# A change to a kernel

A Trainium2 kernel in Tile. Each change is traced through the code before it is run; then its result is given, and at the end why.

## The inputs

From the reference program:

~~~python
D_MODEL = 1024
BATCH = 1
SEQ = 256
DEPTH = 2
N_MIXERS = 2
EPS = 1e-6
LRU_WIDTH = 1280
LRU_BLOCKS = 10
LRU_BLOCK_W = LRU_WIDTH // LRU_BLOCKS
LRU_CONV = 4
LRU_C = 8.0
N_HEADS = 16
HEAD_DIM = 64
N_KV = 4
GROUP = N_HEADS // N_KV
N_BRANCH = 3
CMP_BLOCK = 32
CMP_STRIDE = 16
CMP_HIDDEN = 256
SEL_BLOCK = 64
N_SELECT = 8
WINDOW = 512
Q_BLOCK = 64
FORCED_BONUS = 1e4
NEG = -1e30
Q_COLS = N_HEADS * HEAD_DIM
KV_COLS = 2 * N_KV * HEAD_DIM
NSA_IN = Q_COLS + N_BRANCH * KV_COLS + N_BRANCH * N_HEADS
D_FF = 3072
FFN_CONV = 3
GRID_W = 64
CTX_LEN = 256
CONV_W = 512
CONV_K = 31
NA_HEADS = 8
NA_W = NA_HEADS * HEAD_DIM
NA_KH_MAX = 8
NA_KW = 16
NA_QCW = 16
NA_KCW = 32
NA_NCB = GRID_W // NA_QCW
GQA_Q_HEADS = 8
GQA_KV_HEADS = 2
GQA_Q_W = GQA_Q_HEADS * HEAD_DIM
GQA_KV_W = GQA_KV_HEADS * HEAD_DIM
Q_BLOCK_2 = 128
FFN_HIDDEN = ((8 * D_MODEL + 767) // 768) * 256
ROPE_THETA = 10000.0
NEG_2 = -1e30
IN_WIDTH = sum(IN_SPLITS)
_drawn_inputs = setup_inputs
def setup_inputs(seed=0):
    out = dict(first_inputs(seed))
    for name, value in second_inputs(seed + 1).items():
        if name != "x":
            out[name + "_2"] = value
    return out
def setup_inputs(seed=0):
    import zlib
    import numpy as np
    out = dict(_drawn_inputs(seed))
    spreads = {}
    factors = {'lru_gate_b': 3.116,
     'nsa_cmp_b1': 8.0,
     'ffn_conv_b': 3.666,
     'b_mod_2': 4.288,
     'norm1_g_2': 6.2,
     'norm2_g_2': 2.696,
     'conv_b_2': 8.0,
     'conv_ln_g_2': 6.082,
     'conv_ln_b_2': 8.0,
     'na_rpb_2': 8.0,
     'q_norm_g_2': 8.0,
     'k_norm_g_2': 8.0}
    for name, (base, spread) in spreads.items():
        noise = np.random.default_rng([zlib.crc32(name.encode()), seed]).standard_normal(out[name].shape)
        drawn = base * np.exp(spread * noise) if base else spread * noise
        out[name] = __import__('jax').numpy.asarray(drawn.astype(out[name].dtype))
    for name, factor in factors.items():
        out[name] = (out[name] * factor).astype(out[name].dtype)
    return out
~~~

## The kernel

This version passes the check below. Parts that the changes do not touch are left out, as marked.

~~~python
import numpy as np
import concourse.bass as bass
import concourse.tile as tile
from concourse import mybir
F32 = mybir.dt.float32
F32R = mybir.dt.float32r
AF = mybir.ActivationFunctionType
ALU = mybir.AluOpType
PSUM = bass.MemoryType.PSUM
EPS = 1e-6
NEG = -1e30
T = 256
NH = 16
SLOPES = [2.0 ** (-8.0 * (i + 1) / NH) for i in range(NH)]
VEC = {}
_n = 0
for _name, _c in (
    ("lru_g", 8), ("lru_cw", 40), ("lru_cb", 10), ("lru_gb", 20), ("lru_a", 10),
    ("nsa_g", 8), ("cmp_pos", 32), ("ffn_g", 16), ("ffn_cw", 144), ("ffn_cb", 48),
    ("fin_g", 8), ("b_mod", 96), ("n1_g", 16), ("n2_g", 16), ("cw", 248), ("cb", 8),
    ("ln_g", 8), ("ln_b", 8), ("qn", 2), ("kn", 2), ("fin2_g", 8),
):
    VEC[_name] = (_n, _c)
    _n += _c
NV = _n
CST = {}
# ... lines 27 to 31 left out
NC_ = _n
def head_order():
    return [((2 * p + hf) * 4 + r) for p in range(2) for r in range(4) for hf in range(2)]
def constants():
    c = np.zeros((128, NC_), np.float32)
    def put(name, a):
        o, n = CST[name]
        c[:, o:o + n] = np.asarray(a, np.float32).reshape(128, n)
# ... lines 40 to 49 left out
    put("slp", np.tile(np.array([SLOPES[h] for h in head_order()], np.float32), (128, 1)))
# ... lines 51 to 65 left out
    tt = np.arange(256)
# ... lines 67 to 81 left out
def out_pieces(w, groups):
    out, k = [], 0
    for n in groups:
        out.append(w[128 * k:128 * (k + n)].reshape(n, 128, n, 1024 // n).transpose(2, 1, 0, 3).reshape(n, 128, 1024))
        k += n
    return np.concatenate(out)
def mtiles(w, tiles):
    cols = np.concatenate(tiles)
    return w[:, cols].reshape(8, 128, len(tiles), 128).transpose(2, 1, 0, 3).reshape(len(tiles), 128, 1024)
def tcols(start, n):
    return [np.arange(start + 128 * i, start + 128 * i + 128) for i in range(n)]
def wide(w, cols):
    return w[:, cols].reshape(8, 128, len(cols)).transpose(1, 0, 2).reshape(128, -1)
# ... lines 95 to 98 left out
    def xt(x):
        return np.ascontiguousarray(x.reshape(T, 8, 128).transpose(2, 1, 0))
# ... lines 101 to 104 left out
    def put(name, a):
        o, n = VEC[name]
        vec[:, o:o + n] = np.asarray(a).reshape(n, 128).T
# ... lines 108 to 138 left out
    def kvc(br, kv):
        return 1024 + br * 512 + kv * 256
# ... lines 141 to 171 left out
        tiles = tcols(gk_, 1)
# ... lines 173 to 192 left out
def build(tc, A, out, stop=99):
# ... lines 194 to 196 left out
    copy = nc.scalar.copy
    mm = nc.tensor.matmul
    tt = nc.vector.tensor_tensor
    stt = nc.vector.scalar_tensor_tensor
    ts = nc.vector.tensor_scalar
    AX = mybir.AxisListType.X
    def pool(name, bufs=1, side="left", **kw):
        return tc.tile_pool(name=name, bufs=bufs, side=side, reuse_waits="tile", **kw)
    with ExitStack() as es:
        cp = es.enter_context(pool("cp"))
        wp = es.enter_context(pool("wp"))
        sp = es.enter_context(pool("sp"))
        x = cp.tile([128, 8, T], F32, name="x")
        vec = cp.tile([128, NV], F32, name="vec")
        cst = cp.tile([128, NC_], F32, name="cst")
# ... lines 212 to 214 left out
        def late_loads():
            nc.sync.dma_start(cst, A["cst"])
            nc.sync.dma_start(vec[:, VEC["nsa_g"][0]:NV], A["vec"][:, VEC["nsa_g"][0]:NV])
        def V(name, i, n=1):
            o = VEC[name][0] + i
            return vec[:, o:o + n]
        def C(name, a=0, b=None):
            o, n = CST[name]
            return cst[:, o + a:o + (n if b is None else b)]
        ident = C("ident")
        one2 = C("ones")
        epst = cp.tile([128, 1], F32, name="epst")
        nc.vector.memset(epst, EPS)
        mods = [[cp.tile([128, 48], F32, name=f"mod{l}{s}") for s in range(2)] for l in range(2)]
        extra, wturn = [], [0]
        def wtile(ap, w=1024):
            raw = wp.tile([128, 1024], F32, name="raw", tag="raw", bufs=3)
            nc.sync.dma_start(raw[:, :w], ap)
            i = wturn[0] % (3 + len(extra))
            wturn[0] += 1
            pl = wp if i < 3 else extra[i - 3]
            nb = 3 if i < 3 else extra.count(pl)
            h = pl.tile([128, 1024], F32R, name="wh", tag="wh", bufs=nb)
            l = pl.tile([128, 1024], F32R, name="wl", tag="wl", bufs=nb)
            copy(h[:, :w], raw[:, :w])
            tt(l[:, :w], raw[:, :w], h[:, :w].bitcast(F32), op=ALU.subtract)
            return h[:, :w], l[:, :w]
        def mview(ch, k):
            return [c.rearrange("p (k c) -> p k c", k=k) for c in ch]
        def mtile(ap):
            return mview(wtile(ap), 8)
        def mm3(ps, w, xx, start, stop):
            mm(ps, w[0], xx[0], start=start, stop=False, skip_group_check=True)
            mm(ps, w[0], xx[1], start=False, stop=False, skip_group_check=True)
            return mm(ps, w[1], xx[0], start=False, stop=stop, skip_group_check=True)
        def mm3_halves(pss, ws, xs, first=True):
            for j, (a, b) in enumerate(((0, 0), (0, 1), (1, 0))):
                for hf in range(2):
                    r = slice(hf * 64, hf * 64 + 64)
                    inst = mm(pss[hf], ws[a][r], xs[b][r], start=first and j == 0, stop=j == 2, skip_group_check=True)
            return inst
        def proj(ps, ch, xs, n=slice(0, T), first=True):
            for k in range(8):
                last = mm3(ps, [c[:, k] for c in ch], [a[:, k, n] for a in xs], first and k == 0, k == 7)
            return last
        def bc(ap, n):
            return ap.unsqueeze(1).to_broadcast([ap.shape[0], n, ap.shape[1]])
        def v2(ps):
            return ps.rearrange("p (a t) -> p a t", a=2)
        def rsqrt_small(pl, src, n, scale, nm):
            r = pl.tile([128, n], F32, name=nm, bufs=2)
            v = pl.tile([128, n], F32, name=nm + "v", bufs=2)
            t = pl.tile([128, n], F32, name=nm + "t", bufs=2)
            act(r, src, AF.Sqrt, scale=scale, bias=epst)
            ts(v, src, scale, EPS, op0=ALU.mult, op1=ALU.add)
            nc.vector.reciprocal(r, r)
            tt(t, r, r, op=ALU.mult)
            tt(t, t, v, op=ALU.mult)
            ts(t, t, -0.5, 1.5, op0=ALU.mult, op1=ALU.add)
            tt(r, r, t, op=ALU.mult)
            return r
        def col_sums(ps, o, src, first, last, ncols=T):
            for t in range(ncols // 128):
                mm(ps[:, o + 2 * t:o + 2 * t + 2], src[:, 128 * t:128 * t + 128], one2, start=first and t == 0,
                   stop=last, skip_group_check=True)
        def spread(ps, r, c0, ntok, first=True):
            for t in range(ntok):
                last = mm(ps[:, 128 * t:128 * t + 128], r[:, c0 + 2 * t:c0 + 2 * t + 1].to_broadcast([128, 128]), ident,
                          start=first and t == 0, stop=True, skip_group_check=True)
            return last
        def behind(inst):
            return ExitStack() if inst is None else tc.issue_after(inst.ins)
# ... lines 287 to 290 left out
        def mm_ps(nm="mm"):
            return pmm.tile([128, 512], F32, name=nm, tag="mm", bufs=3)
        def ac_ps(nm="ac"):
            return pmm.tile([128, 512], F32, name=nm, tag="ac", bufs=4)
        xgh = p1.tile([128, 8, T], F32R, name="xgh")
        xgl = p1.tile([128, 8, T], F32R, name="xgl")
        xs = (xgh, xgl)
        class Norm:
            def __init__(self, gname, gi):
                self.g, self.gi = gname, gi
                self.ps = mm_ps("nps")
            def pair(self, i):
# ... lines 303 to 306 left out
                if i == 0:
                    self.acc = p1.tile([128, 2, T], F32, name="sqa2")
                    act(self.acc, x[:, 0:2], AF.Square)
                    return
                sq = sp.tile([128, 2, T], F32, name="sq", bufs=2)
# ... lines 312 to 316 left out
            def finish(self, inst):
                with tc.issue_after(inst.ins):
                    for k in range(2):
                        col_sums(self.ps, 0, self.acc[:, k], k == 0, False)
                        col_sums(self.ps, 0, self.sq[:, k], False, k == 1)
                self.tok = rsqrt_small(sp, self.ps[:, 0:4], 4, 1.0 / 1024, "rt")
                spread(self.ps[:, 256:512], self.tok, 0, 2)
                self.rstd = sp.tile([128, T], F32, name="rstd", bufs=2)
                copy(self.rstd, self.ps[:, 256:512])
        def out_mm(acc, w, y, m, first, last):
            return mm3(acc[m // 2][:, (m % 2) * T:(m % 2) * T + T], [c[:, m * 128:m * 128 + 128] for c in w], y,
                first and m % 2 == 0, last)
        def out_proj(acc, ws, ys, first, last, on_pair=None):
            if not last:
                for w, y, f in zip(ws, ys, (first, False)):
# ... lines 332 to 341 left out
        def out_acc():
            return [ac_ps(f"oacc{i}") for i in range(4)]
        def finish(t=None):
            nc.sync.dma_start(out, x if t is None else t)
        def fold_gains(l, s):
            mv = mods[l][s]
            stt(mv[:, 8:16], mv[:, 8:16], 1.0, V("n1_g", 8 * l, 8), op0=ALU.add, op1=ALU.mult)
            if (l, s) != (1, 1):
                stt(mv[:, 32:40], mv[:, 32:40], 1.0, V("n2_g", 8 * l, 8), op0=ALU.add, op1=ALU.mult)
        def modulation():
            ct = p1.tile([128, 8, 2], F32, name="ct")
            nc.sync.dma_start(ct, A["cT"])
            cs = p1.tile([128, 8, 32], F32, name="cs")
            nc.gpsimd.memset(cs, 0.0)
            th = p1.tile([128, 8, 2], F32, name="cth")
# ... lines 357 to 359 left out
            def steps(l):
                for g in range(3):
                    ps = pmm.tile([128, 512], F32, name="gm", tag="gm", bufs=1)
                    for k in range(8):
                        w = p1.tile([128, 2048], F32, name="gw_", bufs=2)
# ... lines 365 to 369 left out
                    gs = p1.tile([128, 512], F32, name="gs", bufs=1)
                    copy(gs, ps)
                    pt = pmm.tile([128, 512], F32, name="gm", tag="gm", bufs=1)
# ... lines 373 to 381 left out
        GEMV = (6, 0, 0, 8, 8)
        with pool("lru") as lp:
# ... lines 384 to 388 left out
            hgb = lp.tile([128, 20], F32, name="hgb")
            ts(hgb, V("lru_gb", 0, 20), 0.5, None, op0=ALU.mult)
            z1 = lp.tile([128, 10], F32, name="z1")
            z2 = lp.tile([128, 10], F32, name="z2")
            z3 = lp.tile([128, 10], F32, name="z3")
            sp4 = lp.tile([128, 10], F32, name="sp4")
# ... lines 395 to 410 left out
            for i in range(2):
                xp = lp.tile([128, 2, 260], F32, name=f"xp{i}")
                nc.vector.memset(xp[:, :, 0:4], 0.0)
                xps.append(xp)
            xc = lp.tile([128, 10, T], F32, name="xc")
            tr = lp.tile([128, 10, T], F32, name="tr")
            ti = lp.tile([128, 10, T], F32, name="ti")
            aa = lp.tile([128, 10, T], F32, name="aa")
            yb = lp.tile([128, 10, T], F32, name="yb")
            def split2(src):
                h = lp.tile([128, 2, T], F32R, name="s2h", bufs=2)
                l = lp.tile([128, 2, T], F32R, name="s2l", bufs=2)
                copy(h, src)
                tt(l, src, h.bitcast(F32), op=ALU.subtract)
                return h, l
            def gate_w(i):
                n = 1024 if i < 2 else 512
                raw = wp.tile([128, 1024], F32, name="raw", tag="raw", bufs=3)
                nc.sync.dma_start(raw[:, :n], A["lru_gw"][:, 1024 * i:1024 * i + n])
                h = lp.tile([128, 1024], F32R, name="gwh", bufs=2)
                l = lp.tile([128, 1024], F32R, name="gwl", bufs=2)
                copy(h[:, :n], raw[:, :n])
                tt(l[:, :n], raw[:, :n], h[:, :n].bitcast(F32), op=ALU.subtract)
                return [c.rearrange("p (n g d) -> p n g d", n=4, g=2) for c in (h, l)]
# ... lines 435 to 496 left out
        def modulate(n):
            for _ in range(n):
                next(gemv, None)
        with tc.high_priority(offset=-100000):
# ... lines 501 to 503 left out
        def conv_ffn(l, nm, next_norm, middle=iter(())):
            with pool(f"ffn{l}") as fp:
                apads = []
                for i in range(2):
                    ap = fp.tile([128, 2, 258], F32, name=f"apad{i}")
# ... lines 509 to 512 left out
                for j in range(13):
                    cur = None
                    if j < 12:
# ... lines 516 to 526 left out
                        cv = fp.tile([128, 2, T], F32, name="cv", bufs=2)
# ... lines 528 to 537 left out
                        fh = fp.tile([128, 2, T], F32R, name="fh", bufs=2)
                        fl = fp.tile([128, 2, T], F32R, name="fl", bufs=2)
# ... lines 540 to 552 left out
        nm = conv_ffn(0, nm, lambda: Norm("nsa_g", 0))
# ... lines 554 to 556 left out
        with pool("nsa") as np_, ExitStack() as ph:
            px = ph.enter_context(pool("nsx"))
            hrtok = np_.tile([128, 4], F32, name="hrtok")
            w2 = np_.tile([128, 256], F32, name="w2")
            b1t = np_.tile([1, 512], F32, name="b1t")
            on64 = np_.tile([1, 64], F32, name="on64")
# ... lines 563 to 565 left out
            kzh = np_.tile([128, 2, 2, T], F32R, name="kzh")
            kzl = np_.tile([128, 2, 2, T], F32R, name="kzl")
            kcz = np_.tile([128, 2, 32], F32, name="kcz")
            nc.gpsimd.memset(kcz, 0.0)
            blk = px.tile([128, 2, 16, 64], F32, name="blk")
            nc.gpsimd.memset(blk, 0.0)
            hz = px.tile([128, 2, 2, 4, 32], F32, name="hz")
            nc.gpsimd.memset(hz, 0.0)
            def in_pair(t0):
                ps = mm_ps()
                for i in range(2):
                    last = proj(ps[:, i * T:i * T + T], mtile(A["nsa_in"][t0 + i]), xs, first=i == 0)
                    if t0 + i == 0:
                        nm.finish(last)
                        ts(hrtok, nm.tok, 0.5, None, op0=ALU.mult)
                return ps
            for kv in range(2):
                ps = in_pair(2 * kv)
                st = px.tile([128, 2, T], F32, name="st", bufs=2)
                tt(st, v2(ps), bc(nm.rstd, 2), op=ALU.mult)
                bk = px.tile([128, 2, 2, T], F32, name=f"bk{kv}")
# ... lines 587 to 597 left out
            def compress_part(q):
                w1 = []
                for kv in range(2):
                    raw = px.tile([128, 1024], F32, name="w1r", bufs=3)
                    nc.sync.dma_start(raw, A["cmp_w1"][kv, q])
                    w1.append(raw.rearrange("p (j c) -> p j c", j=4))
                for j in range(4):
                    for kv in range(2):
                        mm(ph_ps[kv * 64:kv * 64 + 64, 0:T], blk[:, kv, 4 * q + j], w1[kv][:, j],
                           start=q == 0 and j == 0, stop=False, skip_group_check=True)
            def keys(br):
                ps = in_pair(4 + 2 * br)
                kf = px.tile([128, 2, T], F32, name="kf")
                tt(kf, v2(ps), bc(nm.rstd, 2), op=ALU.mult)
                copy(kzh[:, :, br], kf)
                tt(kzl[:, :, br], kf, kzh[:, :, br].bitcast(F32), op=ALU.subtract)
            vs = np_.tile([128, 2, 2, T], F32, name="vs")
            gts = np_.tile([128, 2, 48], F32, name="gts")
# ... lines 616 to 629 left out
            qf = np_.tile([128, 8, T], F32, name="qf")
            qh = np_.tile([128, 8, T], F32R, name="qh")
            ql = np_.tile([128, 8, T], F32R, name="ql")
            def queries(j):
                query_parts(j, in_pair(8 + 2 * j))
            def query_parts(j, ps):
                for i in range(2):
                    m = 2 * j + i
                    stt(qf[:, m], ps[:, i * T:i * T + T], C("qsc", m, m + 1), nm.rstd, op0=ALU.mult, op1=ALU.mult)
                s = slice(2 * j, 2 * j + 2)
                copy(qh[:, s], qf[:, s])
                tt(ql[:, s], qf[:, s], qh[:, s].bitcast(F32), op=ALU.subtract)
            keys(0)
            compress_part(0)
# ... lines 644 to 652 left out
            hid = px.tile([128, T], F32, name="hid")
# ... lines 654 to 657 left out
            ht = px.tile([128, 2, 64], F32, name="ht")
# ... lines 659 to 672 left out
            vc = np_.tile([128, 2, 64], F32, name="vc")
            pvc = ac_ps("pvc")
            for p in range(2):
                for i in range(2):
                    mm(pvc[:, p * 64:p * 64 + 64], hz[:, i, p].rearrange("p a b -> p (a b)"),
                       w2[:, 128 + i * 64:192 + i * 64], start=i == 0, stop=i == 1)
            copy(vc, pvc[:, 0:128].rearrange("p (a b) -> p a b", a=2))
            values(0)
            values(1)
# ... lines 682 to 684 left out
            pcz = pa_.tile([128, 2, 2, 8, 32], F32, name="pcz")
            nc.gpsimd.memset(pcz, 0.0)
            pct = pa_.tile([128, 4, T], F32, name="pct")
            def cmp_attention(p):
                hs = slice(8 * p, 8 * p + 8)
                for q in range(2):
# ... lines 691 to 694 left out
                    sc = pa_.tile([128, 8, 16], F32, name="sc", bufs=2)
# ... lines 696 to 698 left out
                    mx = pa_.tile([128, 8], F32, name="cmx", bufs=2)
                    nc.vector.tensor_reduce(mx, sc, axis=AX, op=ALU.max)
                    tt(sc, sc, mx.unsqueeze(2).to_broadcast([128, 8, 16]), op=ALU.subtract)
                    act(sc, sc, AF.Exp)
                    nc.vector.tensor_reduce(mx, sc, axis=AX, op=ALU.add)
# ... lines 704 to 707 left out
            def cmp_transpose(p):
                for q in range(2):
                    ptc = ac_ps("ptc")
                    for i in range(2):
                        nc.tensor.transpose(ptc[:, 128 * i:128 * i + 128],
                                            pcz[:, q, p, 4 * i:4 * i + 4].rearrange("p a b -> p (a b)"), ident)
                    copy(pct[:, 2 * p:2 * p + 2, q * 128:q * 128 + 128], ptc[:, 0:256].rearrange("p (a b) -> p a b", a=2))
            dist = C("dist")
            qs = (qh, ql)
            def scores(i):
                p = i // 4
                p0 = pa_.tile([128, 2, 2, 128], F32, name="p0", bufs=3)
                p1_ = pa_.tile([128, 2, 2, T], F32, name="p1", bufs=3)
                mx = pa_.tile([128, 2, 2, 2], F32, name="mx", bufs=3)
                ls = pa_.tile([128, 2, 2, 2], F32, name="ls", bufs=3)
# ... lines 723 to 750 left out
            def flip(p0, p1_):
                pta = pa_.tile([128, 2, 2, T], F32, name="pta", bufs=2)
                ptb = pa_.tile([128, 2, 2, 128], F32, name="ptb", bufs=2)
                tb = ac_ps("tb")
                for hf in range(2):
                    ta = ac_ps("ta")
                    for br in range(2):
                        nc.tensor.transpose(ta[:, br * T:br * T + 128], p0[:, hf, br], ident)
                        nc.tensor.transpose(ta[:, br * T + 128:br * T + T], p1_[:, hf, br, 0:128], ident)
                        nc.tensor.transpose(tb[:, hf * 256 + br * 128:hf * 256 + br * 128 + 128],
                                            p1_[:, hf, br, 128:256], ident)
                    copy(pta[:, hf], v2(ta))
                copy(ptb, tb.rearrange("p (a b t) -> p a b t", a=2, b=2))
                return pta, ptb
            def outputs(i, pta, ptb):
# ... lines 766 to 774 left out
                for hf in range(2):
                    r0 = 32 * (2 * (i % 2) + hf)
                    mm(po[hf * 64:hf * 64 + 64, 0:T], vc[r0:r0 + 32, p], pct[r0:r0 + 32, i // 2],
                       start=False, stop=True, skip_group_check=True)
                copy(qh[:, i], po[:, 0:T])
                tt(ql[:, i], po[:, 0:T], qh[:, i].bitcast(F32), op=ALU.subtract)
            def others():
                for j in (2, 3):
                    ps = pmm.tile([128, 512], F32, name="gm", tag="gm", bufs=1)
# ... lines 784 to 792 left out
                for m in range(4):
                    po = pmm.tile([128, 512], F32, name="gm", tag="gm", bufs=1)
# ... lines 795 to 829 left out
        hh = bb.tile([128, 8, 512], F32R, name="hh")
        hl = bb.tile([128, 8, 512], F32R, name="hl")
        hs = (hh, hl)
        def norm_mod(src, r, l, s, which, gain=None):
            sh, sc = (0, 8) if which == 1 else (24, 32)
            n = slice(s * T, s * T + T)
            mv = mods[l][s]
            gain = mv[:, sc:sc + 8] if gain is None else gain
            for k in range(8):
                t = sp.tile([128, T], F32, name="nt", bufs=2)
                stt(t, src[:, k], gain[:, k:k + 1], r, op0=ALU.mult, op1=ALU.mult)
                act(hh[:, k, n], t, AF.Identity, bias=mv[:, sh + k:sh + k + 1])
                stt(hl[:, k, n], t, mv[:, sh + k:sh + k + 1], hh[:, k, n].bitcast(F32), op0=ALU.add, op1=ALU.subtract)
        class Stats:
            def __init__(self, src):
                self.src = src
                self.acc = sp.tile([128, T], F32, name="sqa", bufs=2)
            def tile(self, k):
                if k == 0:
                    act(self.acc, self.src[:, 0], AF.Square)
                    return
                sq = sp.tile([128, 2, T], F32, name="sq", bufs=2)[:, 0]
                act(sq, self.src[:, k], AF.Square)
                (nc.gpsimd if k < 7 else nc.vector).tensor_tensor(self.acc, self.acc, sq, op=ALU.add)
                if k == 1:
                    act(sp.tile([128, 1], F32, name="pre"), self.src[:, 0, 0:1], AF.Sqrt, scale=0.0, bias=epst)
            def finish(self, inst):
                self.sums(inst)
                return self.spread_out(None)
            def sums(self, inst, alloc=None):
                self.ps = (alloc or ac_ps)("sps")
                with behind(inst):
                    col_sums(self.ps, 0, self.acc, True, True)
                self.r = rsqrt_small(sp, self.ps[:, 0:4], 4, 1.0 / 1024, "rt")
            def spread_out(self, inst):
                with behind(inst):
                    self.spread = spread(self.ps[:, 256:512], self.r, 0, 2)
                return self.ps[:, 256:512]
        class FinalNorm:
            def __init__(self):
                self.ps = mm_ps("fps")
            def pair(self, i):
                for k in (2 * i, 2 * i + 1):
                    g = V("fin_g", k)
                    if k == 0:
                        self.acc = p1.tile([128, 2, T], F32, name="sqa2")
                    sq = sp.tile([128, 2, T], F32, name="sq", bufs=2) if k else self.acc
                    s1, s2 = sq[:, 0], sq[:, 1]
                    act(s1, x[:, k], AF.Square)
                    act(s2, x[:, k], AF.Square, scale=g)
                    if k:
                        tt(self.acc, self.acc, sq, op=ALU.add)
            def finish(self, inst):
# ... lines 883 to 886 left out
                ms = sp.tile([128, 4], F32, name="ms2")
# ... lines 888 to 894 left out
                self.gm = sp.tile([128, 8], F32, name="gm8")
                tt(self.gm, mods[0][0][:, 8:16], V("fin_g", 0, 8), op=ALU.mult)
            def apply(self):
                for k in range(8):
                    stt(x[:, k], x[:, k], V("fin_g", k), self.pb[:, 0:T], op0=ALU.mult, op1=ALU.mult)
        def context():
            with pool("cx0", side="right") as c0:
                cx = c0.tile([128, 8, T], F32, name="cx0")
                nc.sync.dma_start(cx, A["ctxT"])
                yield
                st = Stats(cx)
                for k in range(8):
                    st.tile(k)
                    yield
                st.sums(None, gm_ps)
                for _ in gemv:
                    pass
                yield
                norm_mod(cx, st.spread_out(None), 0, 1, 1)
                yield
        def gm_ps(nm):
            return pmm.tile([128, 512], F32, name=nm, tag="gm", bufs=1)
# ... lines 917 to 921 left out
        def mm_ps(nm="mm"):
            turn[0] += 1
            if turn[0] % 4 == 0:
                return pmm.tile([128, 512], F32, name=nm, tag="gm", bufs=1)
            return pmm.tile([128, 512], F32, name=nm, tag="mm", bufs=3)
        def begin(inst):
            fin.finish(inst)
            norm_mod(x, fin.pb[:, T:512], 0, 0, 1, fin.gm)
            return fin.spread
        if stop == 4:
            return finish()
        def out_group(aps, ys, l, gate, streams, N, after=None):
            nk = len(ys)
            pm_ = 8 // nk
            if after is None:
                for i, a in enumerate(aps):
                    w = mview(wtile(a), nk)
                    for j in range(pm_):
                        m = i * pm_ + j
                        ps = ac_ps("og")
                        for k in range(nk):
                            mm3(ps[:, 0:N], [c[:, k, j * 128:j * 128 + 128] for c in w], ys[k], k == 0, k == nk - 1)
                        for s, src in enumerate(streams):
                            stt(src[:, m], ps[:, s * T:s * T + T], mods[l][s][:, gate + m:gate + m + 1], src[:, m],
                                op0=ALU.mult, op1=ALU.add)
                return None
            ws = [mview(wtile(a), nk) for a in aps]
            stats = None
            for s in reversed(range(len(streams))):
                src = streams[s]
                before, stats = stats, Stats(src)
                n = slice(s * T, s * T + T)
                for m in range(8):
                    w, j = ws[m // pm_], m % pm_
                    ps = ac_ps("og")
                    for k in range(nk):
                        inst = mm3(ps[:, 0:T], [c[:, k, j * 128:j * 128 + 128] for c in w], [a[:, n] for a in ys[k]],
                                   k == 0, k == nk - 1)
                    stt(src[:, m], ps[:, 0:T], mods[l][s][:, gate + m:gate + m + 1], src[:, m],
                        op0=ALU.mult, op1=ALU.add)
                    stats.tile(m)
                    if before and m == 1:
                        after(s + 1, before.finish(inst))
            def begin(inst):
                after(0, stats.finish(inst))
                return stats.spread
            return begin
        def modulation_rows(gd, l):
            sc = []
            for s in range(2):
                cb = gd.tile([128, 1024], F32, name=f"cb{s}")
                nc.sync.dma_start(cb, A["cvec"][s:s + 1].to_broadcast([128, 1024]))
                th = gd.tile([128, 1024], F32, name="gj", bufs=1)
# ... lines 975 to 978 left out
            for m in range(48):
                w = gd.tile([128, 1024], F32, name="gr", bufs=2)
                nc.sync.dma_start(w, A["w_modT"][m])
                for s in range(2 if m < 16 else 1):
                    j = gd.tile([128, 1024], F32, name="gj", bufs=1)
# ... lines 984 to 989 left out
        PACE = ((2, 1, 4), (4, 4, 4))
        MS = ((1, 3), (1, 1))
        NF = ((3, 5, 9, 1), (7, 14, 24, 3))
        def proj_all(pss, chs, n, first=True):
            for k in range(8):
                for ps, ch in zip(pss, chs):
                    last = mm3(ps[:, n], [c[:, k] for c in ch], [a[:, k, n] for a in hs], first and k == 0, k == 7)
            return last
        @contextmanager
        def more_slots(n):
            before = extra[:]
            with pool("wx") as pl:
                extra.extend([pl] * n)
                yield
                extra[:] = before
        def layer(l, e_cv, begin, after):
            nq = 2 if l == 0 else 1
            NQ = nq * T
            W = A[f"w_in{l}"]
            def tile_proj(i, n, ps):
                proj(ps[:, 0:n], mtile(W[i]), hs, n=slice(0, n))
                return ps
            NTG = NF[l][2]
# ... lines 1013 to 1015 left out
            cvp = e_cv.enter_context(pool(f"cv{l}"))
            ofp = e_of.enter_context(pool(f"of{l}"))
            la = e_la.enter_context(pool(f"la{l}"))
            y = cvp.tile([128, 4, NQ], F32, name="y")
            of = [y] + [ofp.tile([128, 4, NQ], F32, name=f"of{b}") for b in (1, 2)]
            vv = la.tile([128, 4, 640], F32, name="vv")
            cwh = cvp.tile([128, 124], F32, name="cwh")
# ... lines 1023 to 1025 left out
            V_PIECES = ((0, 3), (3, 3), (6, 2))
            vch = [mview(wtile(A[f"w_v{l}"][0, :, 320 * k0:320 * (k0 + n)], 320 * n), n) for k0, n in V_PIECES]
            pv = [mm_ps(f"pv{q}") for q in range(4)]
            def v_mm(pv, q, chs, kk):
                n = slice(q * 128, q * 128 + 128)
                w, c = chs[kk // 3], kk % 3
                mm(pv[q][:, :320], hh[:, kk, n], w[0][:, c], start=kk == 0, stop=False)
                mm(pv[q][:, :320], hh[:, kk, n], w[1][:, c], start=False, stop=False)
                mm(pv[q][:, :320], hl[:, kk, n], w[0][:, c], start=False, stop=kk == 7)
# ... lines 1035 to 1044 left out
            for q in (2, 3, 0, 1):
                copy(vv[:, q, 0:320], pv[q][:, 0:320])
            if l == 0:
                fin.apply()
            with pool(f"gq{l}") as gp:
                raw = gp.tile([128, 5, 512], F32, name="raw5")
                pss = ac_ps("pss")
                first = [True]
                def head_sums(i, n, ps):
                    copy(raw[:, i, 0:n], ps[:, 0:n])
                    sq = gp.tile([128, 512], F32, name="hsq", bufs=1)
                    act(sq[:, 0:n], ps[:, 0:n], AF.Square)
                    for t in range(n // 128):
                        o = 8 * i + 2 * t
                        mm(pss[:, o:o + 2], sq[:, 128 * t:128 * t + 128], C("bones"), start=first[0], stop=True,
                           skip_group_check=True)
                        first[0] = False
# ... lines 1062 to 1064 left out
                qg8 = gp.tile([128, 1], F32, name="qg8")
                ts(qg8, V("qn", l), 0.125, None, op0=ALU.mult)
                gkz = [gp.tile([128, 512], F32R, name=f"gk{i}") for i in range(2)]
                if nq == 2:
                    rq = rsqrt_small(sp, pss[:, 0:40], 40, 1.0 / 64, "rq")
                else:
                    rq = sp.tile([128, 40], F32, name="rq0")
# ... lines 1072 to 1076 left out
                def head_norm(i):
# ... lines 1078 to 1086 left out
                    stt(rw, rw, V("kn", l) if i == 0 else qg8, pb[:, 0:n], op0=ALU.mult, op1=ALU.mult)
                    pr = ac_ps("pr")
                    mm(pr[:, 0:T], C("rotm"), raw[:, i, 0:T], start=True, stop=True)
                    t = gp.tile([128, 512], F32, name="hsq", bufs=1)
                    tt(t[:, 0:T], pr[:, 0:T], C("sin"), op=ALU.mult)
                    tt(raw[:, i, 0:T], raw[:, i, 0:T], C("cos"), op=ALU.mult)
                    tt(raw[:, i, 0:T], raw[:, i, 0:T], t[:, 0:T], op=ALU.add)
                head_norm(0)
                copy(gkz[0], raw[:, 0])
                tt(gkz[1], raw[:, 0], gkz[0].bitcast(F32), op=ALU.subtract)
                for i in range(1, 5):
                    head_norm(i)
# ... lines 1099 to 1103 left out
                for q in range(4):
                    copy(vv[:, q, 320:640], pv[q][:, 0:320])
                ups = []
                for c in range(4):
                    u = cvp.tile([128, nq, 286], F32, name=f"up{c}")
# ... lines 1109 to 1112 left out
                    th = la.tile([128, 512], F32, name="pp", bufs=4)
# ... lines 1114 to 1118 left out
                def tanh_gate(m, b):
                    def use(ps):
                        t = tgp.tile([128, NQ], F32, name="tg", bufs=NTG)
                        act(t, ps, AF.Tanh, scale=0.5)
                        tgs[m, b] = t
                    return 21 + 3 * m + b, NQ, use
                def gate(m, b):
                    if (m, b) not in tgs:
                        i, n, use = tanh_gate(m, b)
                        use(tile_proj(i, n, mm_ps("pg"))[:, 0:n])
                def products():
                    ahead = []
                    while True:
# ... lines 1132 to 1139 left out
                        if turn2[0] % 2:
                            ps = pmm.tile([128, 512], F32, name="gm", tag="gm", bufs=1)
# ... lines 1142 to 1149 left out
                def filler(n, inst):
                    with behind(inst):
                        for _ in range(n):
                            inst = next(units) or inst
                    return inst
                def conv_branch():
# ... lines 1156 to 1166 left out
                    mt = cvp.tile([128, 8], F32, name="mt")
# ... lines 1168 to 1171 left out
                    acc = lnp[0].tile([128, NQ], F32, name="lacc")
                    for c in range(4):
# ... lines 1174 to 1177 left out
                        sq = lnp[0].tile([128, 512], F32, name="lsq", bufs=3 - nq)
# ... lines 1179 to 1184 left out
                    yield
                    pr = ac_ps("prl")
                    spread(pr, r, 0, nt)
                    hg = cvp.tile([128, 8], F32, name="hg")
                    ts(hg[:, 0:4], V("ln_g", 4 * l, 4), 0.5, None, op0=ALU.mult)
                    ts(hg[:, 4:8], V("ln_b", 4 * l, 4), 0.5, None, op0=ALU.mult)
                    for c in range(4):
                        tt(y[:, c], pr[:, 0:NQ], y[:, c], op=ALU.mult)
                        sq = lnp[0].tile([128, 512], F32, name="lsq", bufs=3 - nq)
                        act(sq[:, 0:NQ], y[:, c], AF.Tanh, scale=hg[:, c:c + 1], bias=hg[:, 4 + c:5 + c])
# ... lines 1195 to 1198 left out
                def taps(n):
                    for _ in range(min(n, left[0])):
                        next(conv)
                        left[0] -= 1
                def scores(qs, ks_, st, q, ss):
                    ks = slice(0, 512) if st == 0 else slice(T, 512)
                    n0 = st * T + q * 128
                    return mm3_halves([s[:, 0:512 - ks.start] for s in ss], [a[:, n0:n0 + 128] for a in qs],
                                      [a[:, ks] for a in ks_])
                def softmax(s, bias, nk, pace):
                    p = la.tile([128, 512], F32, name="pp", bufs=4)
                    sm = la.tile([128, 8], F32, name="sm", bufs=6)
# ... lines 1211 to 1227 left out
                def flip(ps_, pts, q, nk, inst):
                    with behind(inst):
                        for p, pt in zip(ps_, pts):
                            tp = ac_ps("tp")
                            for k in range(0, nk, 128):
                                nc.tensor.transpose(tp[:, k:k + 128], p[:, k:k + 128], ident)
                            copy(pt[:, 0:nk // 128, q * 128:q * 128 + 128],
                                 tp[:, 0:nk].rearrange("p (k t) -> p k t", t=128))
                def values_out(pts, st, vcols, o):
                    po = ac_ps("po")
                    k0 = 0 if st == 0 else 2
                    for k in range(k0, 4):
                        for hf in range(2):
                            c = vcols[hf]
                            mm(po[hf * 64:hf * 64 + 64, 0:T], vv[:, k, c:c + 64], pts[hf][:, k - k0],
                               start=k == k0, stop=k == 3, skip_group_check=True)
                    copy(o[:, st * T:st * T + T], po[:, 0:T])
                late = []
                def attend(qs, ks_, vcols, o, bias, pace, nf):
                    for st in range(nq):
                        nk = 512 if st == 0 else T
                        pts = [la.tile([128, 4, T], F32, name="pt", bufs=4) for _ in range(2)]
                        for q in range(2):
                            ss = [mm_s("s") for _ in range(2)]
                            inst = scores(qs, ks_, st, q, ss)
                            ps_ = [softmax(ss[hf], bias[:, q, hf] if bias is not None and st == 0 else None, nk, pace)
                                   for hf in range(2)]
                            step(inst, nf)
                            late.append([1, lambda i, a=(ps_, pts, q, nk): flip(*a, i)])
                            if q == 1:
                                late.append([2, lambda i, a=(pts, st, vcols, o): values_out(*a)])
                def step(inst, nf):
                    inst = filler(nf, inst)
                    for e in late[:]:
                        e[0] -= 1
                        if e[0] == 0:
                            late.remove(e)
                            e[1](inst)
                def mm_s(nm):
                    return pmm.tile([128, 512], F32, name=nm, tag="mm", bufs=3)
                queue += [tanh_gate(m, b) for m in range(4) for b in range(3)][:NF[l][2]]
                def gq_split(i):
                    qh = gp.tile([128, NQ], F32R, name="gqh", bufs=2)
                    ql = gp.tile([128, NQ], F32R, name="gql", bufs=2)
                    copy(qh, raw[:, 1 + i, 0:NQ])
                    tt(ql, raw[:, 1 + i, 0:NQ], qh.bitcast(F32), op=ALU.subtract)
                    return qh, ql
                nxt = gq_split(0)
                for i in range(4):
                    cur = nxt
                    if i < 3:
                        nxt = gq_split(i + 1)
                    attend(cur, gkz, [256, 576], of[2][:, i], None, PACE[l][0], NF[l][0])
            with pool(f"na{l}") as gp:
                nas = {}
                def na_parts(i):
                    def use_k(ps):
                        kh = gp.tile([128, 512], F32R, name=f"nkh{i % 2}", bufs=1)
                        kl = gp.tile([128, 512], F32R, name=f"nkl{i % 2}", bufs=1)
                        copy(kh, ps)
                        tt(kl, ps, kh.bitcast(F32), op=ALU.subtract)
                        nas[i] = [(kh, kl)]
                    def use_q(ps):
                        qh = gp.tile([128, NQ], F32R, name="nqh", bufs=2)
                        ql = gp.tile([128, NQ], F32R, name="nql", bufs=2)
                        act(qh, ps, AF.Copy, scale=0.125)
                        stt(ql, ps, 0.125, qh.bitcast(F32), op0=ALU.mult, op1=ALU.subtract)
                        nas[i].append((qh, ql))
                    return [(13 + 2 * i, 512, use_k), (14 + 2 * i, NQ, use_q)]
# ... lines 1297 to 1300 left out
                for i in range(4):
# ... lines 1302 to 1304 left out
                    bias = gp.tile([128, 2, 2, T], F32, name="rpb", bufs=3 - nq)
# ... lines 1306 to 1309 left out
                    c0 = (i // 2) * 320 + (i % 2) * 128
                    attend(cur, ks_, [c0, c0 + 64], of[1][:, i], bias, PACE[l][1], NF[l][1])
                queue += rest
                while late:
# ... lines 1314 to 1316 left out
            e_la.close()
            ohp = e_oh.enter_context(pool(f"oh{l}", side="right"))
            def o_tile(nm):
                return ohp.tile([128, 4, NQ], F32R, name=nm, tag="o", bufs=5)
            def split(b):
                h, lo = o_tile(f"oh{b}"), o_tile(f"ol{b}")
                for c in range(4):
                    copy(h[:, c], of[b][:, c])
                    tt(lo[:, c], of[b][:, c], h[:, c].bitcast(F32), op=ALU.subtract)
                return h, lo
            osp = {b: split(b) for b in (2, 1)}
            e_of.close()
            if l == 0:
                cxt = e_cv.enter_context(pool("cx")).tile([128, 8, T], F32, name="cx")
                nc.sync.dma_start(cxt, A["ctxT"])
                streams[1:] = [cxt]
            sts = streams[:nq]
            with more_slots(MS[l][0]), pool(f"mg{l}") as mp:
                lnp[0] = mp
                yms = [mp.tile([128, 2, NQ], F32, name=f"ym{pr}") for pr in range(4)]
                def branch(pr, b, parts=None):
                    ym = yms[pr]
                    w = mview(wtile(A[f"w_br{l}"][pr, b]), 4)
                    for mi in range(2):
                        gate(2 * pr + mi, b)
                        tg = tgs[2 * pr + mi, b]
                        pb = ac_ps("pb")
                        for k in range(4):
                            inst = mm3(pb[:, 0:NQ], [c[:, k, mi * 128:mi * 128 + 128] for c in w],
                                [a[:, k] for a in osp[b]], k == 0, k == 3)
                        if b == 2:
                            last = stt(ym[:, mi], tg, 1.0, pb[:, 0:NQ], op0=ALU.add, op1=ALU.mult)
                        else:
                            stt(tg, tg, 1.0, pb[:, 0:NQ], op0=ALU.add, op1=ALU.mult)
                            last = tt(ym[:, mi], ym[:, mi], tg, op=ALU.add)
                        if parts is not None:
                            act(parts[0][:, mi], ym[:, mi], AF.Copy, scale=0.5)
                            stt(parts[1][:, mi], ym[:, mi], 0.5, parts[0][:, mi].bitcast(F32),
                                op0=ALU.mult, op1=ALU.subtract)
                        with tc.issue_after(last.ins), tc.issue_after(inst.ins):
                            if left[0]:
                                taps(PACE[l][2])
                            else:
                                next(conv, None)
                for pr in range(4):
                    for b in (2, 1):
                        branch(pr, b)
                for _ in conv:
                    pass
                osp[0] = split(0)
                for grp in range(2):
                    yh, yl = o_tile("yh"), o_tile("yl")
                    for i in range(2):
                        pr = 2 * grp + i
                        branch(pr, 0, (yh[:, 2 * i:2 * i + 2], yl[:, 2 * i:2 * i + 2]))
                    ys = [(yh[:, k], yl[:, k]) for k in range(4)]
                    st = out_group([A[f"w_out{l}"][4 * grp + k] for k in range(4)], ys, l, 16, sts, NQ,
                                   after=grp == 1 and (lambda s, r: norm_mod(streams[s], r, l, s, 2)) or None)
            e_oh.close()
            e_tg.close()
            with more_slots(MS[l][1]), pool(f"gd{l}") as gd, pool(f"ff{l}") as fp:
                rows = modulation_rows(gd, 1) if l == 0 else iter(())
                f0 = 0
                for nf in (4, 4, 4, 4, 2, 4):
                    gh = fp.tile([128, 4, NQ], F32R, name="gh", bufs=2)
                    gl = fp.tile([128, 4, NQ], F32R, name="gl", bufs=2)
                    tiles = []
                    for i in range(nf):
                        chs = [mtile(A[f"w_ffn_in{l}"][2 * (f0 + i) + j]) for j in range(2)]
                        pss = [mm_ps("fg"), mm_ps("fu")]
                        if f0 + i < 2:
# ... lines 1388 to 1392 left out
                            if i == 0:
                                sprd = st(last)
                                continue
                            proj_all(tiles[0][0] + pss, tiles[0][1] + chs, slice(0, T), first=nq == 1)
# ... lines 1397 to 1401 left out
                        for j, (pg, pu) in ready:
                            th = fp.tile([128, NQ], F32, name="fth", bufs=2)
# ... lines 1404 to 1406 left out
                            act(gh[:, j], th, AF.Copy, scale=0.5)
                            done = stt(gl[:, j], th, 0.5, gh[:, j].bitcast(F32), op0=ALU.mult, op1=ALU.subtract)
                            with tc.issue_after(done.ins):
                                for _ in range(3):
# ... lines 1411 to 1413 left out
                    if f0 == 22:
                        for _ in rows:
                            pass
                    st = out_group(aps, [(gh[:, k], gl[:, k]) for k in range(nf)], l, 40, sts, NQ,
                                   after if f0 == 22 else None)
            return st
        def last_norm(s, r):
            for k in range(8):
                stt(x[:, k], x[:, k], V("fin2_g", k), r, op0=ALU.mult, op1=ALU.mult)
                nc.sync.dma_start(out[:, k], x[:, k])
        streams = [x]
        with ExitStack() as e_cv:
            st = layer(0, e_cv, begin, lambda s, r: norm_mod(streams[s], r, 1, s, 1))
            if stop == 5:
                return finish()
            if stop == 6:
                return finish(streams[1])
        with pool("w2") as w2, ExitStack() as e_cv:
            extra[:] = [w2] * 2
            layer(1, e_cv, st, last_norm)(None)
_OUT = ((128, 8, T), "float32")
def kernel(**inputs):
# ... lines 1436 to 1439 left out
    arrays, A = {}, {}
    for name, a in d.items():
        a = np.ascontiguousarray(a)
        arrays[f"in_{name}"] = a
        A[name] = nc.dram_tensor(f"in_{name}", a.shape, mybir.dt.from_np(a.dtype), kind="ExternalInput").ap()
    out = nc.dram_tensor("out_0_dram", _OUT[0], F32, kind="ExternalOutput").ap()
# ... lines 1446 to 1451 left out
~~~

## The check

Each version is built for the chip and then run in the instruction-level simulator with its race detector on. The run must end, and the outputs must be finite and agree with the reference within bounds. A version can fail by a data race, a semaphore race, a deadlock, NaN or inf, wrong values, a read of memory that it has not written, or a refusal by the build. The simulator fills memory that was never written with NaN and refuses most reads of bytes that still belong to an earlier tile. Tile gives a tile its slot at its first write; tiles of one tag take their slots in the order in which the code first writes them, while other ready work may be reordered; a deadlock over slots is found when the kernel is built.

## Change 1, to the kernel above

~~~diff
--- before.py
+++ after.py
@@ -988,7 +988,7 @@
                 tt(mods[l][s][:, :n], mods[l][s][:, :n], V("b_mod", 48 * l, n), op=ALU.add)
                 fold_gains(l, s)
         PACE = ((2, 1, 4), (4, 4, 4))
-        MS = ((1, 3), (1, 1))
+        MS = ((0, 3), (1, 2))
         NF = ((3, 5, 9, 1), (7, 14, 24, 3))
         def proj_all(pss, chs, n, first=True):
             for k in range(8):
@@ -1317,13 +1317,17 @@
             e_la.close()
             ohp = e_oh.enter_context(pool(f"oh{l}", side="right"))
             def o_tile(nm):
-                return ohp.tile([128, 4, NQ], F32R, name=nm, tag="o", bufs=5)
+                return ohp.tile([128, 2, NQ], F32R, name=nm, tag="o", bufs=12)
             def split(b):
-                h, lo = o_tile(f"oh{b}"), o_tile(f"ol{b}")
-                for c in range(4):
-                    copy(h[:, c], of[b][:, c])
-                    tt(lo[:, c], of[b][:, c], h[:, c].bitcast(F32), op=ALU.subtract)
-                return h, lo
+                his, los = [], []
+                for i in range(2):
+                    h, lo = o_tile(f"oh{b}"), o_tile(f"ol{b}")
+                    for c in range(2):
+                        copy(h[:, c], of[b][:, 2 * i + c])
+                        tt(lo[:, c], of[b][:, 2 * i + c], h[:, c].bitcast(F32), op=ALU.subtract)
+                    his += [h[:, 0], h[:, 1]]
+                    los += [lo[:, 0], lo[:, 1]]
+                return his, los
             osp = {b: split(b) for b in (2, 1)}
             e_of.close()
             if l == 0:
@@ -1343,7 +1347,7 @@
                         pb = ac_ps("pb")
                         for k in range(4):
                             inst = mm3(pb[:, 0:NQ], [c[:, k, mi * 128:mi * 128 + 128] for c in w],
-                                [a[:, k] for a in osp[b]], k == 0, k == 3)
+                                [a[k] for a in osp[b]], k == 0, k == 3)
                         if b == 2:
                             last = stt(ym[:, mi], tg, 1.0, pb[:, 0:NQ], op0=ALU.add, op1=ALU.mult)
                         else:
@@ -1364,13 +1368,13 @@
                 for _ in conv:
                     pass
                 osp[0] = split(0)
+                ys = []
+                for pr in range(4):
+                    y = o_tile("yh"), o_tile("yl")
+                    branch(pr, 0, y)
+                    ys += [[a[:, k] for a in y] for k in range(2)]
                 for grp in range(2):
-                    yh, yl = o_tile("yh"), o_tile("yl")
-                    for i in range(2):
-                        pr = 2 * grp + i
-                        branch(pr, 0, (yh[:, 2 * i:2 * i + 2], yl[:, 2 * i:2 * i + 2]))
-                    ys = [(yh[:, k], yl[:, k]) for k in range(4)]
-                    st = out_group([A[f"w_out{l}"][4 * grp + k] for k in range(4)], ys, l, 16, sts, NQ,
+                    st = out_group([A[f"w_out{l}"][4 * grp + k] for k in range(4)], ys[4 * grp:4 * grp + 4], l, 16, sts, NQ,
                                    after=grp == 1 and (lambda s, r: norm_mod(streams[s], r, l, s, 2)) or None)
             e_oh.close()
             e_tg.close()
~~~

### Trace

1. The hunks, in order.
   - `MS`: layer 0 gets 0 extra weight slots in the merge phase (was 1). Layer 1 gets 2 in the FFN phase (was 1). Pool `wx`, tags `wh` and `wl`.
   - `o_tile`: shape `[128, 2, NQ]`, tag `o`, `bufs=12` (was `[128, 4, NQ]`, 5). `split` now builds two pairs of half tiles and returns lists of per-column views.
   - `branch`: the moving operand is `a[k]` in place of `a[:, k]`.
   - Merge tail: four `branch(pr, 0, y)` calls run first, each with its own `yh`/`yl` pair. Then two `out_group` calls take slices of `ys`.

2. Space, layer 0, NQ=512. Tag `o` was 5 × 4 × 512 × 4 = 40960 bytes per partition. It is now 12 × 2 × 512 × 4 = 49152, so it grows by 8192. One `wx` slot held a `wh` and a `wl` of 4096 bytes each, so dropping it returns 8192. The merge phase has the same sum as before. At the time `oh` opens, `e_la` is closed: `vv` 10240 + `pp` 8192 + `pt` 16384, and the `na` pool is gone too. That is more than the 8 KiB of growth. In layer 1 `o` grows by 4096 and the FFN `wx` by 8192, while layer 1's NQ-sized tiles are half as large. No space failure follows from the printed lines.

3. Tag `o` over its 12 slots. `split(2)` takes tiles 0–3 and `split(1)` takes 4–7. `split(0)` takes 8–11. The eight `yh`/`yl` tiles come next and need the slots of tiles 0–7.
   - The last readers of tiles 0–7 are the matmuls in `branch(pr, 2)` and `branch(pr, 1)` for pr 0..3, all traced before `osp[0] = split(0)`. None of them needs a y tile.
   - At the end, 4 tiles of `osp[0]` and 8 y tiles are live: exactly 12. No cycle arises in this tag.

4. Indices. In `split`, i=0 copies `of[b]` columns 0 and 1, and i=1 columns 2 and 3. `his` then has four `[128, NQ]` views in order, and `a[k]` for k 0..3 matches the old `a[:, k]`. `branch` with `parts=y` writes `y[0][:, mi]`, `y[1][:, mi]` for mi 0 and 1, within the size of 2. Pair pr contributes columns 2·pr and 2·pr+1 to `ys`, so `ys[4:8]` is pairs 2 and 3, as before. Operands stay F32R on the PE.

5. Does rebinding `y` harm `conv_branch`, which closes over `y = cvp.tile(...)`? Part of its body is left out. The loop `for _ in conv: pass` exhausts the generator before the new `y = o_tile("yh"), o_tile("yl")`, and `of = [y] + ...` already keeps the old tile for `split(0)`. Nothing visible reads the old name later, so this one is harmless.

6. `more_slots(0)`: `extra.extend([pl] * 0)` adds nothing, and pool `wx` holds no tile. In `wtile`, `i = wturn[0] % (3 + len(extra))` then uses only `wp`, with `nb = 3`. The printed code starts with `extra, wturn = [], [0]`, and the only other assignment shown is `extra[:] = [w2] * 2` just before layer 1. So the layer 0 merge phase has three `wh` and three `wl` slots, where it had four of each. The question is who holds more than three at once.

7. Branches: each loads one `wtile` and its matmuls finish with it, so three slots suffice. `out_group` for grp 0 has `after` None. It loads one `w`, uses it for two m, and goes on. Three slots suffice there as well.

8. `out_group` for grp 1 in layer 0: `after` is the lambda and `aps` has 4 entries, so `nk = 4`, `pm_ = 2`. The line is `ws = [mview(wtile(a), nk) for a in aps]`, four weight tiles. `sts = streams[:nq]` has two streams, since nq=2 and `streams[1:] = [cxt]`. The loop `for s in reversed(range(len(streams)))` runs s=1, then s=0, and each pass reads `ws[m // pm_]`.
   - s=1: m=0,1 read ws[0]; m=2,3 read ws[1]; m=4,5 read ws[2]; m=6,7 read ws[3].
   - s=0: m=0,1 read ws[0] again; m=6,7 read ws[3].

9. Slots by hand: ws[0], ws[1] and ws[2] occupy all three. ws[3] gets its slot at its first write, `copy(h[:, :w], raw[:, :w])`. For that one of the first three must be released, which happens only after its last reader. For ws[0] that is s=0, m=1; for ws[1] s=0, m=3; for ws[2] s=0, m=5. The first possible release is thus after the s=0 matmuls of m=0 and 1.

10. Could the scheduler run those s=0 matmuls ahead of s=1, m=6? Their operands are ready. Their output is `ps = ac_ps("og")`, tag `ac`, `bufs=4`. Tiles of one tag are first written in code order, so og(s=0, m=0) cannot be first written before og(s=1, m=6) and og(s=1, m=7). The writer of og(s=1, m=6) is an `mm3` whose weights are ws[3].
    The cycle: the copy into ws[3] waits for the release of ws[0]. That release waits for the matmul into og(s=0, m=0), which waits for the first write of og(s=1, m=6). That write waits for the copy into ws[3]. Reordering elsewhere does not break it. With the former fourth slot, ws[3] had its own place.

11. Remaining place: layer 1 merge. `extra` is two `w2` entries plus one from `more_slots(1)`, so six slots against four live tiles, and only one stream. The layer 0 FFN has 3 + 3 = 6, and the layer 1 FFN 3 + 2 + 2 = 7, where `extra.count(pl)` gives 2 for both pools. None of these closes a cycle. Raw tiles are freed by the two split instructions, so `raw` with 3 slots does not add one.

12. Weighing: the tag `o` rework, the indices and the name reuse hold up. One fault remains, the slot cycle in layer 0's second `out_group`. It does not depend on timing, and a cycle over slots is found while the kernel is built, before any data is computed. The one reservation is that left-out lines might fill `extra` before layer 0, and no printed line does. The forecast is a deadlock reported by the build.

Verdict before the run: it deadlocks (chance of passing: 6 in 100).

### Result

The version deadlocked.

~~~text
DeadlockException: Deadlock detected!
Tile wh_12504 (needed by I-12506, InstTensorCopy from kernel.py::239) is waiting for a slot of tag 'wh' (without tag= or offset=, a tile's tag is its name) of pool 'wp' (bufs=3); all of that tag's slots are held by wh_12486, wh_12492, wh_12498.
Tile raw_12953 (needed by I-12954, InstDMACopy from kernel.py::232) is waiting for a slot of tag 'raw' (without tag= or offset=, a tile's tag is its name) of pool 'wp' (bufs=3); all of that tag's slots are held by raw_12502, raw_12844, raw_12850.
If the tiles on a line above must be live at the same time, raise bufs= for their tag or give some of them another tag.
  line 1450, in kernel: with tile.TileContext(nc, schedule_with_timeline_sim=True) as tc:
~~~

## Trying a fix

Steps 8 to 10 found it: `wh_12486`, `wh_12492` and `wh_12498` are ws[0] to ws[2], holding all three `wp` slots until the second stream, and `wh_12504` is ws[3]. `raw_12953` waits downstream, behind unsplit raws. No weight may stay held across both streams.

~~~diff
--- before.py
+++ after.py
@@ -946,7 +946,7 @@
                                 op0=ALU.mult, op1=ALU.add)
                 return None
-            ws = [mview(wtile(a), nk) for a in aps]
             stats = None
             for s in reversed(range(len(streams))):
+                ws = [mview(wtile(a), nk) for a in aps]
                 src = streams[s]
                 before, stats = stats, Stats(src)
~~~

Each stream now loads its own weights, so the last reader of ws[0] is m=1 of the same pass and needs nothing from ws[3]. Three slots suffice, and no pool grows, whereas a fourth slot would add 8192 bytes to the merge phase. Layer 0 makes eight more `wtile` calls, shifting the rotation. Consecutive loads still land in distinct slots. The remaining risk is an ordering fault that the deadlock hid. Chance of passing: 86 in 100.

The patched version passed the check.

The patch cures the fault: the check passes, though the patched version was not run on a chip. It gives up sharing pieces across layer 0's streams. The last FFN group reloads four too, though six slots already covered it; no run tested that part alone. "No weight may stay held across both streams" is too strong: a fourth slot also breaks the cycle, if space allows. That `raw_12953` waits downstream is a likely reading, not shown.

## Why change 1 failed

The deciding rule comes from the stated behaviour of Tile: a tile takes its slot at its first write, and tiles of one tag are first written in code order. A list of pieces that is read again by a later pass therefore needs a slot for every piece, unless the early ones can be released before the last is written. Before the change, `more_slots(1)` gave layer 0's merge phase that fourth slot.

On a chip. The build stops while the instructions are being ordered, so no program exists and nothing reaches a chip.

The trace in hindsight. The forecast was right, by the real cause, and steps 8 to 10 decided it. Step 7 is false in one premise: a branch does not load only one `wtile`, because `gate` loads another through `tile_proj` and `mtile` whenever that gate is not yet in `tgs`. Its conclusion stands, since each gate tile is used up by its own projection and three slots still suffice. The sizes in step 2, 40960, 49152 and the growth of 8192, and the slot counts six, six and seven in step 11 hold when recounted. Step 6 is false in calling `extra[:] = [w2] * 2` the only other assignment shown: `more_slots` also has `extra[:] = before`, which only restores the list, so the count stands. Steps 5 and 6 rested partly on left-out lines. The failing run very likely settles the doubt in step 12 as far as it matters, whether `extra` was filled at layer 0's second `out_group`, since the fourth piece asks for a slot in `wp`, where a filled `extra` would have sent one of the four to another pool. The pass of the patched version, with the `MS` entry still 0 and tag `o` untouched, bears out that the slot cycle was the one fault that stopped the check.

To carry over. When a change lowers the slots of a tag, or keeps more of its tiles live, count the pieces that one list keeps live across a repeated loop, and follow output tile order to see whether an early piece can be released before the last is loaded.
